# Expert-weight prefetch for the second quad of each pass: staging buffers, the engine that copies them, routing scratch placement, and the order of gather and gate/up matmuls

A Trainium2 kernel in raw Bass, reviewed for correctness before it was run.

## The reference

~~~python
import jax, jax.numpy as jnp
from jax import lax
import numpy as np
D_MODEL = 1024
BATCH = 1
SEQ = 256
DEPTH = 2
CHUNK = 64
N_A_LAYERS = DEPTH // 2
N_B_LAYERS = DEPTH - N_A_LAYERS
HEAD_DIM = 64
SB_HEADS = D_MODEL // HEAD_DIM
SB_BLOCK = 128
SW_Q_HEADS = D_MODEL // HEAD_DIM
SW_KV_HEADS = max(1, SW_Q_HEADS // 8)
SW_WINDOW = 128
SW_WINDOW_CHUNKS = SW_WINDOW // CHUNK
ROPE_THETA = 10000.0
N_GROUPS = 4
EXPERTS_PER_GROUP = 8
TOP_K_IN_GROUP = 2
EXPERT_FF = D_MODEL // 2
RMS_EPS = 1e-6
NEG_INF = -1e30
kernel_name = "yoco_stickbreak_swa_sink_hmoe"
def rms_norm(x, g):
    xf = x.astype(jnp.float32)
    y = xf * lax.rsqrt(jnp.mean(xf * xf, axis=-1, keepdims=True) + RMS_EPS)
    return (y * g.astype(jnp.float32)).astype(x.dtype)
def rope(x, pos):
    half = HEAD_DIM // 2
    inv = ROPE_THETA ** (-jnp.arange(half, dtype=jnp.float32) / half)
    ang = pos.astype(jnp.float32)[:, None] * inv[None, :]
    cos = jnp.cos(ang)[None, :, None, :]
    sin = jnp.sin(ang)[None, :, None, :]
    xf = x.astype(jnp.float32)
    x1, x2 = xf[..., :half], xf[..., half:]
    out = jnp.concatenate([x1 * cos - x2 * sin, x2 * cos + x1 * sin], axis=-1)
    return out.astype(x.dtype)
def stick_breaking_attention(q, k, v):
    B, S, H, Dh = q.shape
    nb = S // SB_BLOCK
    scale = Dh ** -0.5
    qb = q.reshape(B, nb, SB_BLOCK, H, Dh).transpose(1, 0, 3, 2, 4)
    kpos = jnp.arange(S)
    def block(args):
        qi, bi = args
        z = jnp.einsum('bhqd,bkhd->bhqk', qi, k, preferred_element_type=jnp.float32) * scale
        qpos = bi * SB_BLOCK + jnp.arange(SB_BLOCK)
        causal = kpos[None, :] < qpos[:, None]
        log_beta = jax.nn.log_sigmoid(z)
        log_1m_beta = jnp.where(causal, jax.nn.log_sigmoid(-z), 0.0)
        shifted = jnp.pad(log_1m_beta[..., 1:], ((0, 0), (0, 0), (0, 0), (0, 1)))
        tail = lax.cumsum(shifted, axis=3, reverse=True)
        w = jnp.where(causal, jnp.exp(log_beta + tail), 0.0)
        return jnp.einsum('bhqk,bkhd->bqhd', w.astype(v.dtype), v)
    out = lax.map(block, (qb, jnp.arange(nb)))
    return out.transpose(1, 0, 2, 3, 4).reshape(B, S, H, Dh)
def sliding_window_sink_attention(q, k, v, sinks):
    B, S, Hq, Dh = q.shape
    Hkv = k.shape[2]
    G = Hq // Hkv
    nc = S // CHUNK
    scale = Dh ** -0.5
    qc = q.reshape(B, nc, CHUNK, Hkv, G, Dh)
    def band(t):
        tc = t.reshape(B, nc, CHUNK, Hkv, Dh)
        pieces = [jnp.pad(tc, ((0, 0), (j, 0), (0, 0), (0, 0), (0, 0)))[:, :nc]
                  for j in reversed(range(SW_WINDOW_CHUNKS))]
        return jnp.concatenate(pieces, axis=2)
    kb, vb = band(k), band(v)
    s = jnp.einsum('bcqhgd,bckhd->bchgqk', qc, kb, preferred_element_type=jnp.float32) * scale
    key_chunk_offset = jnp.repeat(jnp.arange(SW_WINDOW_CHUNKS - 1, -1, -1), CHUNK)
    valid = (jnp.arange(nc)[:, None] - key_chunk_offset[None, :]) >= 0
    s = jnp.where(valid[None, :, None, None, None, :], s, NEG_INF)
    sink = sinks.astype(jnp.float32).reshape(Hkv, G)[None, None, :, :, None, None]
    m = jnp.maximum(jnp.max(s, axis=-1, keepdims=True), sink)
    p = jnp.exp(s - m)
    p = p / (jnp.sum(p, axis=-1, keepdims=True) + jnp.exp(sink - m))
    o = jnp.einsum('bchgqk,bckhd->bcqhgd', p.astype(v.dtype), vb)
    return o.reshape(B, S, Hq, Dh)
def hierarchical_moe(x, w_group, b_group, w_router, b_router, w_gate, w_up, w_down):
    B, S, D = x.shape
    xt = x.reshape(B * S, D)
    group_logits = (xt @ w_group).astype(jnp.float32) + b_group.astype(jnp.float32)
    group_probs = jax.nn.softmax(group_logits, axis=-1)
    g_top_p, g_idx = lax.top_k(group_probs, 1)
    group_onehot = jax.nn.one_hot(g_idx[:, 0], N_GROUPS, dtype=jnp.float32)
    expert_logits = jnp.einsum('td,dge->tge', xt, w_router).astype(jnp.float32) + b_router.astype(jnp.float32)
    sel_logits = jnp.einsum('tge,tg->te', expert_logits, group_onehot)
    e_probs = jax.nn.softmax(sel_logits, axis=-1)
    e_top_p, e_idx = lax.top_k(e_probs, TOP_K_IN_GROUP)
    e_top_p = e_top_p / jnp.sum(e_top_p, axis=-1, keepdims=True)
    weights = g_top_p * e_top_p
    exp_w = jnp.sum(jax.nn.one_hot(e_idx, EXPERTS_PER_GROUP, dtype=jnp.float32) * weights[..., None], axis=1)
    combine = (group_onehot[:, :, None] * exp_w[:, None, :]).astype(x.dtype)
    y = jnp.zeros_like(xt)
    for g in range(N_GROUPS):
        h = jax.nn.silu(jnp.einsum('td,edf->tef', xt, w_gate[g])) * jnp.einsum('td,edf->tef', xt, w_up[g])
        y = y + jnp.einsum('tef,efd->td', h * combine[:, g, :, None], w_down[g])
    return y.reshape(B, S, D)
def setup_inputs(seed: int = 0) -> dict:
    key = jax.random.key(seed)
    ks = jax.random.split(key, 20)
    f32 = jnp.float32
    D, NA, NB, L = D_MODEL, N_A_LAYERS, N_B_LAYERS, DEPTH
    G, Eg, F = N_GROUPS, EXPERTS_PER_GROUP, EXPERT_FF
    def nrm(k, shape, scale):
        return jax.random.normal(k, shape, f32) * scale
    def gain(k, shape):
        return 1.0 + 0.02 * jax.random.normal(k, shape, f32)
    sb_w = SB_HEADS * HEAD_DIM
    q_w = SW_Q_HEADS * HEAD_DIM
    kv_w = 2 * SW_KV_HEADS * HEAD_DIM
    return {
        "x": jax.random.normal(ks[0], (BATCH, SEQ, D), f32),
        "a_norm": gain(ks[1], (NA, D)),
        "a_w_qkv": nrm(ks[2], (NA, D, 3 * sb_w), D ** -0.5),
        "a_w_o": nrm(ks[3], (NA, sb_w, D), sb_w ** -0.5),
        "kv_norm": gain(ks[4], (D,)),
        "kv_w": nrm(ks[5], (D, kv_w), D ** -0.5),
        "b_norm": gain(ks[6], (NB, D)),
        "b_w_q": nrm(ks[7], (NB, D, q_w), D ** -0.5),
        "b_sinks": nrm(ks[8], (NB, SW_Q_HEADS), 0.5),
        "b_w_o": nrm(ks[9], (NB, q_w, D), q_w ** -0.5),
        "ffn_norm": gain(ks[10], (L, D)),
        "moe_w_group": nrm(ks[11], (L, D, G), D ** -0.5),
        "moe_b_group": nrm(ks[12], (L, G), 0.01),
        "moe_w_router": nrm(ks[13], (L, D, G, Eg), D ** -0.5),
        "moe_b_router": nrm(ks[14], (L, G, Eg), 0.01),
        "moe_w_gate": nrm(ks[15], (L, G, Eg, D, F), D ** -0.5),
        "moe_w_up": nrm(ks[16], (L, G, Eg, D, F), D ** -0.5),
        "moe_w_down": nrm(ks[17], (L, G, Eg, F, D), F ** -0.5),
        "final_norm": gain(ks[18], (D,)),
    }
def reference(x, a_norm, a_w_qkv, a_w_o, kv_norm, kv_w, b_norm, b_w_q, b_sinks, b_w_o,
              ffn_norm, moe_w_group, moe_b_group, moe_w_router, moe_b_router,
              moe_w_gate, moe_w_up, moe_w_down, final_norm):
    B, S, D = x.shape
    pos = jnp.arange(S, dtype=jnp.int32)
    h = x
    k_shared = None
    v_shared = None
    for layer in range(DEPTH):
        if layer < N_A_LAYERS:
            i = layer
            qkv = rms_norm(h, a_norm[i]) @ a_w_qkv[i]
            q, k, v = jnp.split(qkv, 3, axis=-1)
            shp = (B, S, SB_HEADS, HEAD_DIM)
            o = stick_breaking_attention(q.reshape(shp), k.reshape(shp), v.reshape(shp))
            h = h + o.reshape(B, S, SB_HEADS * HEAD_DIM) @ a_w_o[i]
        else:
            i = layer - N_A_LAYERS
            if i == 0:
                kv = rms_norm(h, kv_norm) @ kv_w
                k_s, v_s = jnp.split(kv, 2, axis=-1)
                k_shared = rope(k_s.reshape(B, S, SW_KV_HEADS, HEAD_DIM), pos)
                v_shared = v_s.reshape(B, S, SW_KV_HEADS, HEAD_DIM)
            q = rope((rms_norm(h, b_norm[i]) @ b_w_q[i]).reshape(B, S, SW_Q_HEADS, HEAD_DIM), pos)
            o = sliding_window_sink_attention(q, k_shared, v_shared, b_sinks[i])
            h = h + o.reshape(B, S, SW_Q_HEADS * HEAD_DIM) @ b_w_o[i]
        h = h + hierarchical_moe(rms_norm(h, ffn_norm[layer]), moe_w_group[layer], moe_b_group[layer],
                                 moe_w_router[layer], moe_b_router[layer], moe_w_gate[layer],
                                 moe_w_up[layer], moe_w_down[layer])
    return rms_norm(h, final_norm)
_drawn_inputs = setup_inputs
def setup_inputs(seed=0):
    import zlib
    import numpy as np
    out = dict(_drawn_inputs(seed))
    spreads = {}
    factors = {'kv_norm': 3.284,
     'b_norm': 7.267,
     'b_sinks': 8.0,
     'moe_b_router': 3.561,
     'final_norm': 2.909}
    for name, (base, spread) in spreads.items():
        noise = np.random.default_rng([zlib.crc32(name.encode()), seed]).standard_normal(out[name].shape)
        drawn = base * np.exp(spread * noise) if base else spread * noise
        out[name] = __import__('jax').numpy.asarray(drawn.astype(out[name].dtype))
    for name, factor in factors.items():
        out[name] = (out[name] * factor).astype(out[name].dtype)
    return out
~~~

## The kernel before

This version passed the check below.

Parts that the change does not touch are left out, as marked.

~~~python
from contextlib import ExitStack
import numpy as np
import concourse.bass as bass
from concourse import mybir
F32 = mybir.dt.float32
BF16 = mybir.dt.bfloat16
I32 = mybir.dt.int32
U32 = mybir.dt.uint32
ALU = mybir.AluOpType
ACT = mybir.ActivationFunctionType
AX = mybir.AxisListType
P = 128
SEQ, D = 256, 1024
T = SEQ // P
KD = D // P
DH = 64
HEADS = D // DH
PAIRS = HEADS // 2
KVH = 2
CHUNK = 64
NCH = SEQ // CHUNK
NG, NE = 4, 8
EXP = NG * NE
NPAD = 8
NLOG = NPAD + EXP
FF = D // 2
CAP = 32
QUAD = P // CAP
RING = 12
SLOT = 4096
NQ = EXP // QUAD
SLOTS_QUAD = 3 * QUAD
N_A, N_B = 8, 5
WARM_START = 3
FIRST_BLOCKS = ((0, 1), (1, 2), (2, 4), (4, 8))
WARM_LAST = (3, 3, 0)
EPS = 1e-6
OTHER_GROUP = -1.0e30
FAR = 10000.0
SCALE = DH ** -0.5
N_THR = SEQ // CAP - 1
N_GAIN = 5
A_ID = 0
A_GAIN = A_ID + P
A_REST = A_GAIN + N_GAIN * KD
A_IOTA = A_REST
A_THR = A_IOTA + CAP
A_ROUTER = A_THR + 8
A_FOLD = A_ROUTER + 2 * KD * NLOG
A_BIAS = A_FOLD + NLOG
N_FIXED = A_BIAS + 2 * NLOG
A_TRI = N_FIXED
N_TRI = 5 * P
A_ROPE = A_TRI + N_TRI
C_COS, C_SIN, C_SINK = 0, T * DH, 2 * T * DH
N_ROPE = C_SINK + PAIRS
N_SMALL = A_ROPE + N_ROPE
SCR_A, SCR_B = 4, 2
FIRST_AT = 6
A_AT = (None, 9, 0, 1, 2, 3, 6, 7)
B_AT = (10, 8, 9, 0, 1)
MOE_AT = ((10, 11, 8, 9, 0, 1, 2, 3, 4, 5, 6, 7), (4, 5, 6, 7, 10, 11, 8, 9, 2, 3, 0, 1))
LOADS = [(0, 1), (1, 1), (2, 2), (4, 2), (6, 2), (8, 1), (9, 1), (10, 1), (11, 1)]
LAPS_FEW = range(2, NQ - 1)
LOADS_FEW = [(0, 4), (4, 4), (8, 4)]
LOADS_SECOND = [(0, 1), (1, 1), (2, 1), (3, 1)] + LOADS[3:]
# ... lines 67 to 156 left out
def build(nc, x, first_in_, small_in, w_a, w_moe0, w_b, w_moe1, final_norm, out):
    w_moe = (w_moe0, w_moe1)
    ctx = ExitStack()
    with ctx:
        def sb(name, shape, dt=F32):
            return ctx.enter_context(nc.sbuf_tensor(name, shape, dt))
        def sem(name):
            return ctx.enter_context(nc.semaphore(name))
# ... lines 165 to 181 left out
        ps = ctx.enter_context(nc.psum_tensor("ps", [P, 8, 512], F32))
# ... lines 183 to 189 left out
        xg = xT[:, 0:KD // 2, :].rearrange("p k n -> p (k n)").rearrange("p (k n) -> p k n", k=KD)
        def cutter(flat, size):
            at = [0]
            def cut(n):
# ... lines 194 to 212 left out
        gain_a = stage[:, 0:KD]
        cut = cutter(ring[:, SCR_B:SCR_B + 2, :].rearrange("p b n -> p (b n)"), 2 * SLOT)
        q_rows = cut(T * D).rearrange("p (t n) -> p t n", t=T)
        kdup = cut(KVH * SEQ).rearrange("p (h k) -> p h k", h=KVH)
# ... lines 217 to 222 left out
        kr = pB[:, 0, 0:4, :].rearrange("p m k -> p (m k)").rearrange("p (r n) -> p r n", r=2)
        k2 = oT[:, 0:2, :].rearrange("p t n -> p (t n)").rearrange(
            "p (t h a d) -> p t h a d", t=T, h=KVH, a=2)
        ropes = oT[:, 2:6, :].rearrange("p t n -> p (t n)").rearrange("p (b n) -> p b n", b=2)
        pT = xT[:, :, :].rearrange("p k n -> p (k n)").rearrange(
            "p (b m n) -> p b m n", b=2, m=PAIRS)
        flat_o = oT[:, :, :].rearrange("p k n -> p (k n)")
        cut = cutter(flat_o, KD * SEQ)
        selg = cut(T * QUAD * CAP).rearrange("p (t n) -> p t n", t=T)
        selT = cut(2 * T * P).rearrange("p (x t n) -> p x t n", x=2, t=T)
        yq = cut(D // 4)
        lgT = flat_o[:, T * QUAD * CAP:T * QUAD * CAP + T * P].rearrange("p (t n) -> p t n", t=T)
        tiny = cutter(flat_o[:, D:2 * D], D)
        logit = tiny(T * NLOG).rearrange("p (t n) -> p t n", t=T)
        gtop8 = tiny(T * 8).rearrange("p (t n) -> p t n", t=T)
        etop8 = tiny(T * 8).rearrange("p (t n) -> p t n", t=T)
        gne = tiny(T * NG).rearrange("p (t n) -> p t n", t=T)
        gexp = tiny(T * NG).rearrange("p (t n) -> p t n", t=T)
        gsum = tiny(T)
        oh = tiny(2 * T * EXP).rearrange("p (r t n) -> p r t n", r=2, t=T)
        among = tiny(T * EXP).rearrange("p (t n) -> p t n", t=T)
        e2 = tiny(T)
        w12 = tiny(2 * T).rearrange("p (r t) -> p r t", r=2)
        thr = tiny(8)
        ahead = xT[:, KD // 2:KD, :].rearrange("p k n -> p (k n)")
        fgain = ring[:, MOE_AT[1][0], 0:D]
        flat_x = xT[:, :, :].rearrange("p k n -> p (k n)").rearrange("p (t n) -> p t n", t=T)
        acc = ps[:, 0:4, :].rearrange("p c (t n) -> p t c n", t=T)
        B_ROW = 3
        B_GU, B_Y, B_HT, B_SEL = 4, 5, 6, 7
        B_XG = (B_SEL, B_Y)
        B_LOGIT = (4, 7)
        B_KV = 3
        first_in = [sem(f"first_in{i}") for i in range(len(FIRST_BLOCKS))]
        gained = sem("gained")
        diag_done = sem("diag_done")
        rstd_row = sem("rstd_row")
        normed = sem("normed")
        landed = [sem(f"landed{i}") for i in range(RING)]
        many_landed = [[sem(f"many_landed{l}{j}") for j in range(3)] for l in range(2)]
        half_landed = sem("half_landed")
        most_landed = sem("most_landed")
        first_landed = sem("first_landed")
        gu_first = sem("gu_first")
        gu_third = sem("gu_third")
        second_in = [sem(f"second_in{l}") for l in range(2)]
        ahead_in = [sem(f"ahead_in{l}") for l in range(2)]
        ahead_copied = [sem(f"ahead_copied{l}") for l in range(2)]
        freed = sem("freed")
        x_in = [sem(f"x_in{t}") for t in range(T)]
        const_in = sem("const_in")
        params_in = sem("params_in")
        tri_in = sem("tri_in")
        rope_in = sem("rope_in")
        prepared = sem("prepared")
        fgain_in = sem("fgain_in")
        zeroed = sem("zeroed")
        squared = sem("squared")
        var_done = sem("var_done")
        rstd_done = sem("rstd_done")
# ... lines 283 to 350 left out
        WO_BANKS = ((0, 1, 2, 3), (7, 2, 3, 7))
        SIGNAL = [[MOE_AT[l][s0] for s0, n in LOADS for _ in range(n)] for l in range(2)]
        PER = [[int(b in SIGNAL[l]) for b in range(RING)] for l in range(2)]
        IN_A = [A_AT.count(b) for b in range(RING)]
        IN_B = [B_AT.count(b) for b in range(RING)]
        def slot(b):
            return ring[:, b, :]
        def wait_a(eng, i):
# ... lines 359 to 380 left out
        def sums_stand(eng, its):
            eng.wait_ge(summed, its * QUAD)
        def passes(eng, layer, before, quad, begin=None, laps=None):
            def quads(r):
                if laps:
# ... lines 386 to 400 left out
        def _(sp_):
            def load(b, src, its=0, used=0, n=SLOT):
                if isinstance(its, int):
                    if its * SLOTS_QUAD + used:
                        sp_.wait_ge(freed, its * SLOTS_QUAD + used)
                else:
                    sp_.wait_ge(freed, its * SLOTS_QUAD + used)
                sp_.dma_start(slot(b)[:, 0:n], src[:, 0:n]).then_inc(landed[b], 16)
            for i in range(len(FIRST_BLOCKS)):
                c0, c1 = first_offsets(i)
# ... lines 411 to 423 left out
            def load_layer(layer, before):
                def source(g, s, n):
                    lap = w_moe[layer][bass.ds(g, 1)]
                    return lap[:, P * SLOT * s:P * SLOT * (s + n)].rearrange("a (p n) -> (a p) n", p=P)
                def issue_many(g, its, s, n):
                    src = source(g, s, n)
                    sp_.wait_ge(freed, its * SLOTS_QUAD + (layer * RING + s + n))
                    b = min(MOE_AT[layer][s:s + n])
                    sp_.dma_start(ring[:, b:b + n, :].rearrange("p b n -> p (b n)"), src
                                  ).then_inc(many_landed[layer][s // 4], 16)
                def tell(s, count):
                    sp_.wait_ge(many_landed[layer][s // 4], count)
                    for b in dict.fromkeys(SIGNAL[layer][s:s + 4]):
                        sp_.sem_inc(landed[b], 16)
                    if s == 0:
                        sp_.sem_inc(first_landed, 16)
                    if s + 4 == SLOTS_QUAD:
                        sp_.sem_inc(half_landed, 16)
                        sp_.sem_inc(most_landed, 16)
                def load_few(g, its, count, last_told):
                    issue_many(g, its, 0, 4)
                    if last_told is not None:
                        tell(8, last_told)
                    issue_many(g, its, 4, 4)
                    tell(0, count)
                    issue_many(g, its, 8, 4)
                    tell(4, count)
                def laps(r):
                    def at(g):
                        lit = sp_.snap(r * NQ + g)
                        return sp_.snap(lit + before)
                    seen = sp_.snap(r * (16 * len(LAPS_FEW)))
                    load_quad(0, at(0), False)
                    load_second(1, at(1), sp_.snap(r * 80 + 80), sp_.snap(r + 1))
                    first = LAPS_FEW[0]
                    load_few(first, at(first), seen + 16, None)
                    with nc.Fori(0, len(LAPS_FEW) - 1, engines=[sp_.engine]) as i:
                        g, count = sp_.snap(i + (first + 1)), sp_.snap(seen + i * 16)
                        load_few(g, at(g), count + 32, count + 16)
                    after = LAPS_FEW[-1] + 1
                    load_quad(after, at(after), True, sp_.snap(seen + 16 * len(LAPS_FEW)))
                    for g in range(after + 1, NQ):
                        load_quad(g, at(g), True)
                def load_second(g, its, second, copied):
                    half = SLOT // 2
                    place = [slot(MOE_AT[layer][s]) for s in range(4)]
                    src = [source(g, s, 1) for s in range(4)]
                    taken = its * SLOTS_QUAD + layer * RING
                    block = SLOT // 4
                    sp_.wait_ge(half_psum, T * (layer + 1))
                    sp_.dma_start(ahead, src[0][:, 0:block]).then_inc(ahead_in[layer], 16)
                    sp_.wait_ge(gu_first, its)
                    sp_.dma_start(place[0][:, block:half], src[0][:, block:half]).then_inc(second_in[layer], 16)
                    sp_.wait_ge(freed, taken + 1)
                    sp_.dma_start(place[0][:, half:], src[0][:, half:]).then_inc(landed[MOE_AT[layer][0]], 16)
                    sp_.wait_ge(gu_third, its)
                    sp_.dma_start(place[1][:, 0:half], src[1][:, 0:half]).then_inc(second_in[layer], 16)
                    sp_.wait_ge(freed, taken + 2)
                    sp_.dma_start(place[1][:, half:], src[1][:, half:]).then_inc(second_in[layer], 16)
                    for s in (2, 3):
                        sp_.wait_ge(freed, taken + (s + 1))
                        sp_.dma_start(place[s], src[s]).then_inc(second_in[layer], 16)
                    for s, n in LOADS_SECOND[4:]:
                        b = MOE_AT[layer][s]
                        sp_.wait_ge(freed, taken + (s + n))
                        if s == SLOTS_QUAD - 1:
                            last = source(g, s, n)
                            m, r = slice(half, 3 * SLOT // 4), slice(3 * SLOT // 4, SLOT)
                            sp_.dma_start(slot(b)[:, 0:half], last[:, 0:half]).then_inc(half_landed, 16)
                            sp_.dma_start(slot(b)[:, m], last[:, m]).then_inc(most_landed, 16)
                            sp_.dma_start(slot(b)[:, r], last[:, r]).then_inc(landed[b], 16)
                        else:
                            sp_.dma_start(ring[:, b:b + n, :].rearrange("p b n -> p (b n)"), source(g, s, n)
                                          ).then_inc(landed[b], 16)
                        if s == 4:
                            sp_.wait_ge(second_in[layer], second)
                            for told in (1, 2):
                                sp_.sem_inc(landed[MOE_AT[layer][told]], 16)
                            sp_.wait_ge(ahead_copied[layer], copied)
                            sp_.sem_inc(first_landed, 16)
                def load_quad(g, its, early, last_told=None):
                    for s, n in LOADS:
                        src = source(g, s, n)
                        b, r = MOE_AT[layer][s], slice(0, SLOT)
                        if s == 2 and last_told is not None:
                            tell(8, last_told)
                        if s == 0:
                            r = slice(SLOT // 2, SLOT)
                            if early:
                                sp_.wait_ge(gu_first, its)
                            else:
                                sp_.wait_ge(freed, its * SLOTS_QUAD + (layer * RING + 1))
                            sp_.dma_start(slot(b)[:, 0:SLOT // 2], src[:, 0:SLOT // 2]).then_inc(first_landed, 16)
                        sp_.wait_ge(freed, its * SLOTS_QUAD + (layer * RING + s + n))
                        if n == 2:
                            sp_.dma_start(ring[:, b:b + n, :].rearrange("p b n -> p (b n)"), src
                                          ).then_inc(landed[b], 16)
                            continue
                        if s == SLOTS_QUAD - 1:
                            m, r = slice(SLOT // 2, 3 * SLOT // 4), slice(3 * SLOT // 4, SLOT)
                            sp_.dma_start(slot(b)[:, 0:SLOT // 2], src[:, 0:SLOT // 2]).then_inc(half_landed, 16)
                            sp_.dma_start(slot(b)[:, m], src[:, m]).then_inc(most_landed, 16)
                        sp_.dma_start(slot(b)[:, r], src[:, r]).then_inc(landed[b], 16)
                return passes(sp_, layer, before, load_quad, None, laps)
            n1 = load_layer(0, 0)
            its = sp_.snap(n1 * NQ)
            for i in range(N_B):
                load(B_AT[i], w_b[i], its, MOE_AT[0].index(B_AT[i]) + 1, KD * 256 if i == 0 else SLOT)
                if i == 2:
                    sp_.wait_ge(freed, its * SLOTS_QUAD + MOE_AT[0].index(SCR_B + 1) + 1)
                    sp_.dma_start(angles_sinks, small_in[:, A_ROPE:N_SMALL]).then_inc(rope_in, 16)
            n2 = load_layer(1, its)
            sp_.wait_ge(freed, sp_.snap((n1 + n2) * NQ) * SLOTS_QUAD + RING + 1)
            sp_.dma_start(fgain, bc(final_norm.rearrange("(a n) -> a n", a=1), 0, P)
                          ).then_inc(fgain_in, 16)
# ... lines 539 to 542 left out
            sp_.wait_ge(stored, 16 * 2 * T)
        @block.gpsimd
        def _(pool):
            for _ in range(RING - N_A - 1):
                pool.sem_inc(freed, 1)
            nc.gpsimd.memset(expo[:, :], -0.5)
            nc.gpsimd.memset(one[:, :], 1.0)
            nc.gpsimd.memset(leave[:, :, 0:P + 1:P], 0.0)
            nc.gpsimd.memset(qT[:, :, :], 0.0).then_inc(zeroed, 1)
            pool.wait_ge(zeroed, 1)
            def norm(n):
                for t in range(T):
                    pool.wait_ge(squared, T * n + t + 1)
                    one = slice(t, t + 1)
                    nc.gpsimd.tensor_scalar(ss[:, 1, one], ss[:, 0, one], 1.0 / D, EPS, ALU.mult, ALU.add
                                            ).then_inc(var_done, 1)
                    pool.wait_ge(var_done, T * n + t + 1)
                    nc.gpsimd.tensor_tensor(ss[:, 2, one], ss[:, 1, one], expo[:, :],
                                            ALU.pow).then_inc(rstd_done, 1)
            def free(done, count):
                pool.wait_ge(done, count)
                pool.sem_inc(freed, 1)
            def free_experts(layer, before):
                pool.wait_ge(counted, layer + 1)
                nc.gpsimd.tensor_copy(npass[:, layer:layer + 1], cnt[:, 1:2]).then_inc(routed, 1)
                def free_quad(g, it, lit):
                    for e in range(QUAD):
                        for done in (gu_half, gu_psum, y_psum):
                            free(done, it * QUAD + (e + 1))
                return passes(pool, layer, before, free_quad)
            norm(0)
            free(v_psum, 4)
            for i in range(4):
                free(qk_psum, 2 * (i + 1))
            pool.wait_ge(params_in, 16)
            for l, gi in enumerate((1, 4)):
                nc.gpsimd.tensor_tensor(wr[:, l, :, :], wr[:, l, :, :],
                                        bc(gain[:, gi, :].unsqueeze(2), 2, NLOG), ALU.mult)
            pool.wait_ge(tri_in, 16)
            nc.gpsimd.tensor_copy(counting[:, 0, :], strict)
            nc.gpsimd.tensor_scalar(counting[:, 1, :], nones, -1.0, None, ALU.mult).then_inc(prepared, 1)
            pool.wait_ge(prepared, 1)
            for i in range(2):
                free(o_psum, PAIRS)
            for i in range(2):
                free(wo_psum, 3 + i)
            norm(1)
            n1 = free_experts(0, 0)
            norm(2)
            for _ in range(RING - N_B - 3):
                pool.sem_inc(freed, 1)
            for _ in range(2):
                free(kv_psum, 1)
            for i in range(4):
                t, half = i // 2, i % 2
                pool.wait_ge(rope_dve, i + 1)
                r = q_rows[:, t, 512 * half:512 * (half + 1)]
                nc.gpsimd.tensor_tensor(r, r, ropes[:, half, :], ALU.add).then_inc(rope_done, 1)
                if i == 1:
                    pool.wait_ge(kv_done, 1)
                    nc.gpsimd.memset(pB[:, 0, :, CHUNK:2 * CHUNK], 0.0).then_inc(zeroed, 1)
                if t == T - 1:
                    free(q_psum, i + 1)
# ... lines 606 to 613 left out
        def _(act):
            after_attention = ps[:, 5:7, :].rearrange("p b n -> p (b n)")
            def square(n, t, its=None):
# ... lines 617 to 627 left out
                nc.scalar.activation(unread, rows, ACT.Square,
                                     accum_out=ss[:, 0, t:t + 1]).then_inc(squared, 1)
            def store_transposed(n, t, gains, done=xt_act):
                act.wait_ge(xt_psum, T * (n - 1) + t + 1)
                for gi, dst in gains:
# ... lines 633 to 636 left out
                    for k in range(4):
                        last = nc.scalar.activation(dst[:, k, P * t:P * (t + 1)], src[:, k, :], ACT.Copy,
                                                    scale=gain[:, gi, k:k + 1])
                last.then_inc(done, 1)
            nc.scalar.memzero(idx8[:, 0, 0, 0:1]).then_inc(y_act, 1)
            for t in range(T):
# ... lines 643 to 649 left out
            for i in range(PAIRS + 2):
# ... lines 651 to 664 left out
                if 0 <= i - 2 < PAIRS:
# ... lines 666 to 669 left out
                    nc.scalar.activation(wA[:, m % 2, :, :], ps[:, 4:6, 0:3 * P], ACT.Copy
                                         ).then_inc(wt_done, 1)
            def moe(layer, before):
                gi = 1 + 3 * layer
                square(1 + 2 * layer, 0)
# ... lines 675 to 679 left out
                act.wait_ge(gsub_done, 2 * layer + 2)
                nc.scalar.activation(e2, e2, ACT.Exp).then_inc(gexp_done, 1)
                def quad(g, it, lit):
                    for k in range(KD):
# ... lines 684 to 686 left out
                    for e in range(QUAD):
                        b = e % 2
                        if e % 2:
                            act.wait_ge(selt_psum, it * (QUAD // 2) + (e // 2 + 1))
                            nc.scalar.activation(selT.rearrange("p x t n -> p (x t n)"), ps[:, B_SEL, :],
                                                 ACT.Copy).then_inc(selt_done, 1)
                        act.wait_ge(gu_psum, it * QUAD + (e + 1))
                        nc.scalar.activation(sil[:, b, :], ps[:, B_GU, 0:P], ACT.Silu
                                             ).then_inc(silu_done, 1)
                        act.wait_ge(y_psum, it * QUAD + (e + 1))
                        nc.scalar.activation(yq, ps[:, B_Y, 0:D // 4], ACT.Copy).then_inc(y_act, 1)
                return passes(act, layer, before, quad)
# ... lines 699 to 746 left out
            n2 = moe(1, its)
            act.wait_ge(selg_done, act.snap((n1 + n2) * NQ) + 2)
            for t in range(T):
                square(4, t, act.snap((n1 + n2) * NQ))
        @block.vector
        def _(dve):
# ... lines 753 to 761 left out
            V = nc.vector
            def store_transposed(n, gains, done=xt_dve):
                for t in range(T):
                    dve.wait_ge(xt_psum, T * (n - 1) + t + 1)
                    for gi, dst in gains:
# ... lines 767 to 770 left out
                        else:
                            last = V.tensor_tensor(d, src, bc(gain[:, gi, 4:8].unsqueeze(2), 2, P), ALU.mult)
                    last.then_inc(done, 1)
            V.memset(cnt[:, :], 0.0)
            for i, (k0, k1) in enumerate(FIRST_BLOCKS):
# ... lines 776 to 827 left out
            def add_attention(layer, i):
                r = slice(512 * (i % 2), 512 * (i % 2 + 1))
                dve.wait_ge(wo_psum, 4 * layer + i + 1)
                V.tensor_tensor(h[:, i // 2, r], h[:, i // 2, r], ps[:, WO_BANKS[layer][i], :], ALU.add
                                ).then_inc(h_done, 1)
# ... lines 833 to 891 left out
            def share(layer):
                link(V.reciprocal(w12[:, 0, :], w12[:, 0, :]))
                shares = mark(V.tensor_tensor(w12[:, 1, :], w12[:, 0, :], e2, ALU.mult))
                fullest = mark(V.reduce_max(cnt[:, 0:1], ps[:, B_HT, 0:EXP], AX.X))
                dve.wait_ge(vchain, shares)
                for r in range(2):
                    last = V.tensor_tensor(oh[:, r, :, :], oh[:, r, :, :],
                                           spread(w12[:, r, :].unsqueeze(2), EXP), ALU.mult)
                weighted = mark(last)
                dve.wait_ge(vchain, fullest)
                V.tensor_scalar(thr[:, 0:N_THR], par[:, A_THR:A_THR + N_THR], cnt[:, 0:1], 1.0,
                                ALU.is_lt, ALU.add, accum_out=cnt[:, 1:2]).then_inc(counted, 1)
                dve.wait_ge(vchain, weighted)
                link(V.tensor_tensor(tokw[:, :, :], oh[:, 0, :, :], oh[:, 1, :, :], ALU.add))
            def moe(layer, before):
                store_transposed(1 + 2 * layer, [(None, xT)])
                route(layer)
                def by_expert(rows):
                    return rows.rearrange("p (e s) -> p e s", e=QUAD)
                def chosen_rows(cols):
                    for t in range(T):
                        last = V.tensor_tensor(by_expert(selg[:, t, :]), bc(iota.unsqueeze(1), 1, QUAD),
                                               bc(rank[:, t, cols].unsqueeze(2), 2, CAP), ALU.is_equal)
                    return last
                def select(cols, chosen):
                    chosen_rows(cols).then_inc(sel_done, 1)
                    dve.wait_ge(sel_done, chosen)
                    for t in range(T):
                        last = V.tensor_scalar(selg[:, t, :], selg[:, t, :], ss[:, 2, t:t + 1], None,
                                               ALU.mult)
                    last.then_inc(selg_done, 1)
                select(slice(0, QUAD), 1 if layer == 0 else dve.snap(before * 2 + 2))
                share(layer)
                def begin(r):
                    V.tensor_scalar(rank[:, :, EXP:EXP + QUAD], rank[:, :, 0:QUAD], float(-CAP), None, ALU.add)
                    landed_now, read_now = dve.snap(r * 16 + 16), dve.snap(r * NQ + before + 1)
                    dve.wait_ge(ahead_in[layer], landed_now)
                    dve.wait_ge(gu_first, read_now)
                    V.tensor_copy(slot(MOE_AT[layer][0])[:, 0:SLOT // 4], ahead).then_inc(ahead_copied[layer], 1)
                def quad(g, it, lit):
                    cols = bass.ds(g * QUAD, QUAD)
                    dve.wait_ge(xg_psum, it * KD + KD)
                    chosen_rows(cols).then_inc(sel_done, 1)
                    dve.wait_ge(sel_done, it * 2 + (2 + layer))
                    for t in range(T):
                        last = V.tensor_tensor(by_expert(selg[:, t, :]), by_expert(selg[:, t, :]),
                                               bc(tokw[:, t, cols].unsqueeze(2), 2, CAP), ALU.mult)
                    last.then_inc(selw_done, 1)
                    V.tensor_scalar(rank[:, :, cols], rank[:, :, cols], float(-CAP), None, ALU.add)
                    for e in range(QUAD):
                        b = e % 2
# ... lines 943 to 947 left out
                    select(bass.ds(g * QUAD + QUAD, QUAD), it * 2 + (3 + layer))
                return passes(dve, layer, before, quad, begin)
            n1 = moe(0, 0)
            its = dve.snap(n1 * NQ)
            for t in range(T):
                sums_stand(dve, its)
                V.tensor_copy(quarters(h, t, 1), acc[:, t, 2:4, :]).then_inc(added[t], 1)
            store_transposed(2, [(2, xTkv)], xkv_dve)
            store_transposed(2, [(3, xT)])
            def rope(dst, src, tmp, t, nh):
                hd = DH // 2
                for o, i, c0, c in ((dst, src, C_COS, slice(0, DH)),
                                    (tmp[:, :, 0:hd], src[:, :, hd:DH], C_SIN, slice(0, hd)),
                                    (tmp[:, :, hd:DH], src[:, :, 0:hd], C_SIN, slice(hd, DH))):
# ... lines 962 to 1055 left out
        def _(pe):
            MM = nc.tensor.matmul
# ... lines 1058 to 1099 left out
            def project_out(layer, i, its=None, m0=0, m1=KD):
# ... lines 1101 to 1109 left out
                if m1 == KD:
                    last.then_inc(wo_psum, 1)
            for i in range(PAIRS + 3):
                if i < PAIRS:
# ... lines 1114 to 1117 left out
                    for j, stored in enumerate((qt_stored, kt_stored)):
                        if m:
                            pe.wait_ge(stored, m)
                        for k in range(KD):
                            c0 = 256 * j + P * (m % 2)
                            last = MM(ps[:, j, 0:SEQ], w[:, k, c0:c0 + P], xT[:, k, :],
                                      start=k == 0, stop=k == KD - 1)
                        last.then_inc(qk_psum if j else q_psum_a, 1)
                if i == PAIRS:
                    pe.wait_ge(o_done, 4)
# ... lines 1128 to 1185 left out
            def moe(layer, before):
# ... lines 1187 to 1227 left out
                def quad(g, it, lit):
                    pe.wait_ge(selg_done, it + (1 + layer))
                    def gather(ks):
                        for k in ks:
                            if k >= 2:
                                pe.wait_ge(xg_done, it * KD + (k - 1))
                            for t in range(T):
                                last = MM(ps[:, B_XG[k % 2], 0:QUAD * CAP], h[:, t, P * k:P * (k + 1)],
                                          selg[:, t, :], start=t == 0, stop=t == T - 1)
                            last.then_inc(xg_psum, 1)
                    def gate_up(e, half, k0=0, k1=4):
                        s = 3 * e + half
                        if s == 0 and k0 == 0:
                            pe.wait_ge(first_landed, it * 16 + 16)
                        elif s != 1 or k0 == 0:
                            wait_m(pe, layer, s, before, lit)
                        w = slot(MOE_AT[layer][s]).rearrange("p (k u f) -> p k u f", k=4, u=2)
                        for k in range(k0, k1):
                            kk = 4 * half + k
                            if e == 0:
                                pe.wait_ge(xg_done, it * KD + (kk + 1))
                            for j in range(4):
                                last = MM(ps[CAP * j:CAP * (j + 1), B_GU, 0:2 * P].rearrange(
                                              "p (u f) -> p u f", u=2),
                                          xg[:, kk, CAP * e:CAP * (e + 1)],
                                          w[:, k, :, P * j:P * (j + 1)],
                                          start=kk == 0, stop=kk == KD - 1, skip_group_check=True)
                        if k1 < 4:
                            last.then_inc(gu_third if half else gu_first, 1)
                        else:
                            last.then_inc(gu_psum if half else gu_half, 1)
                    def keep_warm(e, i):
                        if e == QUAD - 1:
                            warm(B_HT, WARM_LAST[i])
                    gather(range(3))
                    gate_up(0, 0, 0, 2)
                    gather(range(3, 4))
                    gate_up(0, 0, 2, 4)
                    gather(range(KD // 2, KD))
                    def transpose_shares(e0):
                        pe.wait_ge(selw_done, it + 1)
                        for x in range(2):
                            for t in range(T):
                                at = P * (T * x + t)
                                for c in range(4):
                                    last = MM(ps[CAP * c:CAP * (c + 1), B_SEL, at:at + P],
                                              selg[:, t, CAP * (e0 + x):CAP * (e0 + x + 1)], ident,
                                              start=True, stop=True, skip_group_check=True)
                        last.then_inc(selt_psum, 1)
                    for e in range(QUAD):
                        b = e % 2
                        if e % 2:
                            transpose_shares(e - 1)
                        if e:
                            keep_warm(e, 0)
                            gate_up(e, 0)
                            keep_warm(e, 1)
                        if e:
                            gate_up(e, 1)
                            combine(it, e - 1)
                        else:
                            gate_up(0, 1, 0, 2)
                            gate_up(0, 1, 2, 4)
                        pe.wait_ge(ht_done, it * QUAD + (e + 1))
                        pe.wait_ge(y_act, it * QUAD + (e + 1))
                        keep_warm(e, 2)
                        if e == QUAD - 1:
                            pe.wait_ge(half_landed, it * 16 + 16)
                        else:
                            wait_m(pe, layer, 3 * e + 2, before, lit)
                        w = slot(MOE_AT[layer][3 * e + 2]).rearrange("p (j n) -> p j n", j=4)
                        for j in range(4):
                            if e == QUAD - 1 and j == 2:
                                pe.wait_ge(most_landed, it * 16 + 16)
                            if e == QUAD - 1 and j == 3:
                                wait_m(pe, layer, 3 * e + 2, before, lit)
                            for c in range(4):
                                last = MM(ps[CAP * c:CAP * (c + 1), B_Y, 0:256],
                                          hT[:, b, CAP * j:CAP * (j + 1)],
                                          w[:, j, 256 * c:256 * (c + 1)],
                                          start=j == 0, stop=j == 3, skip_group_check=True)
                        last.then_inc(y_psum, 1)
                    combine(it, QUAD - 1)
                return passes(pe, layer, before, quad)
            n1 = moe(0, 0)
            its = pe.snap(n1 * NQ)
            transpose_rows(2)
            def project_q(i, k0=0, k1=KD):
                t, half = i // 2, i % 2
                if k0 == 0:
                    wait_b(pe, 1 + half, its)
                if k0 == 0 and i >= 2:
                    pe.wait_ge(rope_dve, i - 1)
                w = slot(B_AT[1 + half]).rearrange("p (k n) -> p k n", k=KD)
# ... lines 1322 to 1431 left out
def kernel(**inputs):
# ... lines 1433 to 1448 left out
    args = [nc.dram_tensor(n, a.shape, mybir.dt.from_np(a.dtype), kind="ExternalInput").ap()
            for n, a in arrays.items()]
    args.append(nc.dram_tensor("out_0", (1, SEQ, D), F32, kind="ExternalOutput").ap())
# ... lines 1452 to 1455 left out
~~~

## The change

The first half of the second quad's first weight slot is now prefetched whole into two staging blocks, `ahead` in `xT` and `further` in `oT`. GpSimd copies both into the ring slot as soon as the first quad has read that half. The routing scratch that used to sit in `oT` moves to the dead first half of `xT`, and the pieces needed after the first selection go into the dead `lgT` area. SP waits on the PE semaphores directly for the next three reuses, and PE starts the second gate/up half of expert 0 before its last gather.

~~~diff
--- before.py
+++ after.py
@@ -231,21 +231,23 @@
         selg = cut(T * QUAD * CAP).rearrange("p (t n) -> p t n", t=T)
         selT = cut(2 * T * P).rearrange("p (x t n) -> p x t n", x=2, t=T)
         yq = cut(D // 4)
         lgT = flat_o[:, T * QUAD * CAP:T * QUAD * CAP + T * P].rearrange("p (t n) -> p t n", t=T)
-        tiny = cutter(flat_o[:, D:2 * D], D)
+        tiny = cutter(xT[:, 0:KD // 2, :].rearrange("p k n -> p (k n)"), D)
+        shares = cutter(flat_o[:, T * QUAD * CAP:T * QUAD * CAP + T * P], T * P)
         logit = tiny(T * NLOG).rearrange("p (t n) -> p t n", t=T)
         gtop8 = tiny(T * 8).rearrange("p (t n) -> p t n", t=T)
         etop8 = tiny(T * 8).rearrange("p (t n) -> p t n", t=T)
         gne = tiny(T * NG).rearrange("p (t n) -> p t n", t=T)
         gexp = tiny(T * NG).rearrange("p (t n) -> p t n", t=T)
         gsum = tiny(T)
-        oh = tiny(2 * T * EXP).rearrange("p (r t n) -> p r t n", r=2, t=T)
+        oh = shares(2 * T * EXP).rearrange("p (r t n) -> p r t n", r=2, t=T)
         among = tiny(T * EXP).rearrange("p (t n) -> p t n", t=T)
-        e2 = tiny(T)
-        w12 = tiny(2 * T).rearrange("p (r t) -> p r t", r=2)
-        thr = tiny(8)
+        e2 = shares(T)
+        w12 = shares(2 * T).rearrange("p (r t) -> p r t", r=2)
+        thr = shares(8)
         ahead = xT[:, KD // 2:KD, :].rearrange("p k n -> p (k n)")
+        further = flat_o[:, D:2 * D]
         fgain = ring[:, MOE_AT[1][0], 0:D]
         flat_x = xT[:, :, :].rearrange("p k n -> p (k n)").rearrange("p (t n) -> p t n", t=T)
         acc = ps[:, 0:4, :].rearrange("p c (t n) -> p t c n", t=T)
         B_ROW = 3
@@ -263,11 +265,12 @@
         half_landed = sem("half_landed")
         most_landed = sem("most_landed")
         first_landed = sem("first_landed")
         gu_first = sem("gu_first")
-        gu_third = sem("gu_third")
+        place_read = sem("place_read")
         second_in = [sem(f"second_in{l}") for l in range(2)]
         ahead_in = [sem(f"ahead_in{l}") for l in range(2)]
+        further_in = [sem(f"further_in{l}") for l in range(2)]
         ahead_copied = [sem(f"ahead_copied{l}") for l in range(2)]
         freed = sem("freed")
         x_in = [sem(f"x_in{t}") for t in range(T)]
         const_in = sem("const_in")
@@ -453,9 +456,9 @@
                         lit = sp_.snap(r * NQ + g)
                         return sp_.snap(lit + before)
                     seen = sp_.snap(r * (16 * len(LAPS_FEW)))
                     load_quad(0, at(0), False)
-                    load_second(1, at(1), sp_.snap(r * 80 + 80), sp_.snap(r + 1))
+                    load_second(1, at(1), sp_.snap(r * 48 + 48), sp_.snap(r * 2 + 2))
                     first = LAPS_FEW[0]
                     load_few(first, at(first), seen + 16, None)
                     with nc.Fori(0, len(LAPS_FEW) - 1, engines=[sp_.engine]) as i:
                         g, count = sp_.snap(i + (first + 1)), sp_.snap(seen + i * 16)
@@ -469,21 +472,20 @@
                     place = [slot(MOE_AT[layer][s]) for s in range(4)]
                     src = [source(g, s, 1) for s in range(4)]
                     taken = its * SLOTS_QUAD + layer * RING
                     block = SLOT // 4
+                    sp_.wait_ge(wo_psum, 4 * (layer + 1))
+                    sp_.dma_start(further, src[0][:, block:half]).then_inc(further_in[layer], 16)
                     sp_.wait_ge(half_psum, T * (layer + 1))
                     sp_.dma_start(ahead, src[0][:, 0:block]).then_inc(ahead_in[layer], 16)
-                    sp_.wait_ge(gu_first, its)
-                    sp_.dma_start(place[0][:, block:half], src[0][:, block:half]).then_inc(second_in[layer], 16)
-                    sp_.wait_ge(freed, taken + 1)
+                    read = sp_.snap((its - 1) * QUAD + 1)
+                    sp_.wait_ge(gu_half, read)
                     sp_.dma_start(place[0][:, half:], src[0][:, half:]).then_inc(landed[MOE_AT[layer][0]], 16)
-                    sp_.wait_ge(gu_third, its)
-                    sp_.dma_start(place[1][:, 0:half], src[1][:, 0:half]).then_inc(second_in[layer], 16)
-                    sp_.wait_ge(freed, taken + 2)
-                    sp_.dma_start(place[1][:, half:], src[1][:, half:]).then_inc(second_in[layer], 16)
-                    for s in (2, 3):
-                        sp_.wait_ge(freed, taken + (s + 1))
+                    for s, done in ((1, gu_psum), (2, y_psum)):
+                        sp_.wait_ge(done, read)
                         sp_.dma_start(place[s], src[s]).then_inc(second_in[layer], 16)
+                    sp_.wait_ge(freed, taken + 4)
+                    sp_.dma_start(place[3], src[3]).then_inc(second_in[layer], 16)
                     for s, n in LOADS_SECOND[4:]:
                         b = MOE_AT[layer][s]
                         sp_.wait_ge(freed, taken + (s + n))
                         if s == SLOTS_QUAD - 1:
@@ -496,12 +498,12 @@
                             sp_.dma_start(ring[:, b:b + n, :].rearrange("p b n -> p (b n)"), source(g, s, n)
                                           ).then_inc(landed[b], 16)
                         if s == 4:
                             sp_.wait_ge(second_in[layer], second)
+                            sp_.wait_ge(ahead_copied[layer], copied)
+                            sp_.sem_inc(first_landed, 16)
                             for told in (1, 2):
                                 sp_.sem_inc(landed[MOE_AT[layer][told]], 16)
-                            sp_.wait_ge(ahead_copied[layer], copied)
-                            sp_.sem_inc(first_landed, 16)
                 def load_quad(g, its, early, last_told=None):
                     for s, n in LOADS:
                         src = source(g, s, n)
                         b, r = MOE_AT[layer][s], slice(0, SLOT)
@@ -568,9 +570,18 @@
                 def free_quad(g, it, lit):
                     for e in range(QUAD):
                         for done in (gu_half, gu_psum, y_psum):
                             free(done, it * QUAD + (e + 1))
-                return passes(pool, layer, before, free_quad)
+                def begin(r):
+                    landed_now, read_now = pool.snap(r * 16 + 16), pool.snap(r * NQ + before + 1)
+                    for i, (block_in, read, block) in enumerate(((ahead_in, gu_first, ahead),
+                                                                 (further_in, gu_first, further))):
+                        pool.wait_ge(block_in[layer], landed_now)
+                        pool.wait_ge(read, read_now)
+                        pool.sem_inc(place_read, 1)
+                        nc.gpsimd.tensor_copy(slot(MOE_AT[layer][0])[:, SLOT // 4 * i:SLOT // 4 * (i + 1)], block
+                                              ).then_inc(ahead_copied[layer], 1)
+                return passes(pool, layer, before, free_quad, begin)
             norm(0)
             free(v_psum, 4)
             for i in range(4):
                 free(qk_psum, 2 * (i + 1))
@@ -923,12 +934,8 @@
                 select(slice(0, QUAD), 1 if layer == 0 else dve.snap(before * 2 + 2))
                 share(layer)
                 def begin(r):
                     V.tensor_scalar(rank[:, :, EXP:EXP + QUAD], rank[:, :, 0:QUAD], float(-CAP), None, ALU.add)
-                    landed_now, read_now = dve.snap(r * 16 + 16), dve.snap(r * NQ + before + 1)
-                    dve.wait_ge(ahead_in[layer], landed_now)
-                    dve.wait_ge(gu_first, read_now)
-                    V.tensor_copy(slot(MOE_AT[layer][0])[:, 0:SLOT // 4], ahead).then_inc(ahead_copied[layer], 1)
                 def quad(g, it, lit):
                     cols = bass.ds(g * QUAD, QUAD)
                     dve.wait_ge(xg_psum, it * KD + KD)
                     chosen_rows(cols).then_inc(sel_done, 1)
@@ -1251,20 +1258,23 @@
                                               "p (u f) -> p u f", u=2),
                                           xg[:, kk, CAP * e:CAP * (e + 1)],
                                           w[:, k, :, P * j:P * (j + 1)],
                                           start=kk == 0, stop=kk == KD - 1, skip_group_check=True)
-                        if k1 < 4:
-                            last.then_inc(gu_third if half else gu_first, 1)
-                        else:
+                        if k1 < 4 and half == 0:
+                            last.then_inc(gu_first, 1)
+                        elif k1 == 4:
                             last.then_inc(gu_psum if half else gu_half, 1)
                     def keep_warm(e, i):
                         if e == QUAD - 1:
                             warm(B_HT, WARM_LAST[i])
                     gather(range(3))
                     gate_up(0, 0, 0, 2)
                     gather(range(3, 4))
                     gate_up(0, 0, 2, 4)
-                    gather(range(KD // 2, KD))
+                    gather(range(KD // 2, KD - 1))
+                    gate_up(0, 1, 0, 2)
+                    gather(range(KD - 1, KD))
+                    gate_up(0, 1, 2, 4)
                     def transpose_shares(e0):
                         pe.wait_ge(selw_done, it + 1)
                         for x in range(2):
                             for t in range(T):
@@ -1284,11 +1294,8 @@
                             keep_warm(e, 1)
                         if e:
                             gate_up(e, 1)
                             combine(it, e - 1)
-                        else:
-                            gate_up(0, 1, 0, 2)
-                            gate_up(0, 1, 2, 4)
                         pe.wait_ge(ht_done, it * QUAD + (e + 1))
                         pe.wait_ge(y_act, it * QUAD + (e + 1))
                         keep_warm(e, 2)
                         if e == QUAD - 1:
~~~

## The check

The check is the build for the chip, then a run in the instruction-level simulator with its race detector on. The run must end, and the outputs must be finite and agree with the reference within bounds. The ways it can end:

A. it passes
B. a data race: two accesses to the same memory (SBUF, PSUM or DRAM) that nothing orders, a PSUM bank conflict among them
C. a semaphore race: a wait that different increments can meet, or an increment or clear that is not ordered with a wait and can change what the wait sees
D. deadlock or hang: instructions wait on each other for ever, whether the build finds the cycle, the simulator stops, or the run times out
E. NaN or inf turns up in an output or on the way
F. wrong values: finite, but they differ from the reference by more than the check allows
G. a read of memory that was never written or still holds another tile's data, or an access out of bounds
H. the build refuses the kernel: no space, an operand or instruction that the hardware rules do not allow, or a check of the builder such as low-precision accumulation
I. the chip stops the program with an error

## The review, before the run

**Routing scratch in `xT`.** This place deserves the least trust, because `tiny` now lies under both the router's input and `xg`.
- The cuts are `logit` 0–79, `gtop8` 80–95, `etop8` 96–111, `gne` 112–119, `gexp` 120–127, `gsum` 128–129 and `among` 130–193. All fall in the k = 0 row of `xT`.
- `logit` for token tile 0 touches only tile 0's columns, so a router matmul still reading tile 1 is not disturbed. The pieces above column 128 should need both tiles' logits; `route` is not shown.
- ACT writes `xg` over this area only after `xg_psum`. PE raises that after `pe.wait_ge(selg_done, it + (1 + layer))`, and DVE raises `selg_done` inside `select`.
- After `select`, DVE runs `share`, which reads `w12`, `e2`, `oh`, `cnt`, `par` and `ps`, and writes `w12`, `oh`, `cnt`, `thr` and `tokw`. None of these is in `tiny`. `gsum` must be consumed inside `route`, since `share` opens with the reciprocal of a `w12` already formed.

**`shares` over `lgT` and `selT`.** It uses 128 + 2 + 4 + 8 = 142 of 256 columns. `oh` and `e2` derive from logits that PE computed from `lgT`, so `lgT` has been read by then. ACT writes `selT` only after `selt_psum`, which follows `selw_done`, which DVE raises after `share`. Safe. The local `shares` in `share` shadows the cutter harmlessly.

**`further` = `flat_o[:, D:2D]`.** `selg`, `selT` and `yq` fill 256 + 512 + 256 = 1024 columns, exactly the first D, so no visible buffer shares this region during the MoE. `sp_.wait_ge(wo_psum, 4 * (layer + 1))` covers every PE read of `oT`. In pass r+1 the DMA comes after SP's wait for `ahead_copied` at 2r+2, so the earlier copy has finished. The later `ropes` writes are ordered through `first_landed`, PE and `summed`.

**Slot 0 of quad 1.** Each k occupies 1024 columns, and `gate_up(0, 0, 0, 2)` reads 0–2047 before raising `gu_first`. Both GpSimd copies wait for that. The upper half is refilled after `gu_half` reaches `(its-1)*4+1`, which is expert 0's second step. The two writers touch disjoint columns. PE reads the lower half only after `first_landed`, which SP raises after both copies.

**Slots 1 to 3.** `gu_psum` and `y_psum` at the same count release slots 1 and 2. Slot 3 waits for `freed` at `taken + 4`. `second_in` receives three increments of 16, matching `r * 48 + 48`. `ahead_copied` receives two per pass, matching `r * 2 + 2`. `landed` increments follow the previous quad's waits.

**Deadlock.** GpSimd now blocks in `begin` before it frees anything. It needs `ahead_in`, `further_in` and quad 0's `gu_first`.
- SP issues both DMAs after `load_quad(0)`, whose `freed` waits are met by frees made before `begin`: the attention slots for r = 0, the previous pass otherwise.
- SP's waits on `gu_half`, `gu_psum` and `y_psum` bypass GpSimd. The first `freed` wait comes after both staging DMAs are issued. No cycle.

**Reordered PE work.** `gate_up(0,1,0,2)` needs `xg_done` at 6 of 8, and gathers 4 and 5 precede it. Gather 7 writes bank 5 after `xg_done` ≥ 6, so k = 5 has been evacuated. Gate/up stays in bank 4. DVE's `xg_psum` wait at 8 comes later, but nothing PE needs before gather 7 depends on it. Slot 1 arrival depends only on earlier quads. `gu_first` still rises once per quad, and `gu_psum` and `gu_half` four times each.

**Smaller points.** `place_read` is incremented and never waited on in the visible code, which is harmless. `gu_third` has no visible user left. DVE's `begin` keeps the `rank` update, and before its reader DVE waits on `sel_done`, which its own later `chosen_rows` raises. GpSimd touches only SBUF here, and the Trainium skill's "GPSIMD Engine Reference" page lists `tensor_copy` among its operations. Matmul arithmetic keeps its accumulation order.

What stays open is hidden code: `route`, `passes`, `warm`, and the discarded output of `square`, which appears to use PSUM banks 5–6 after attention.

Chances: A 85%, B 6%, C 1%, D 3%, E 1%, F 2%, G 1%, H 1%, I 0%.

Forecast: A

## The result

The version passed the check. It also gave the right result on a Trainium2 chip.

## Which parts matter

Each of these was run through the same check:

- the change without its part at lines 500 to 572 (from `for told in (1, 2):`) of the kernel before: deadlocked ("DeadlockException: Deadlock detected! / simulate(): machine quiescent with 6 timeline(s) still parked — deadlock: /   core 0 I-1045: parked on SemWait { wait: SyncWait { sync_type: semaphore, id: 206, ant_name: Some("xg_psum"), wait_mode: sem_ge_reg, wait_value: None, wait_reg: Some("Activation_tmp_1042") }, receive_overhead_ns: 8 }")

## Why

**The copy and its counter.** The run with a part left out decides this place. That run lacked the hunk around `for told in (1, 2):` and the GpSimd `begin`, and it deadlocked with Activation parked on `xg_psum`.

Without `begin`, nothing in the printed code increments `ahead_copied`, because the change also deletes the DVE copy. SP still waits on `ahead_copied[layer]` for `r * 2 + 2` before `sp_.sem_inc(first_landed, 16)`. In code order, PE issues `gather(range(3))`, then `gate_up(0, 0, 0, 2)`, which waits on `first_landed`, and only then `gather(range(3, 4))`. PE would stop there in the second quad with later `xg_psum` increments still unissued. Activation waits for PE, PE for SP, and SP for a copy that no engine makes.

The message fits this chain, but it prints one parked timeline of six and no wait value, so the trip and the middle links come from the code. With `begin` present, two copies per pass meet `r * 2 + 2`.

**GpSimd blocks before it frees.** `begin` waits for both staging blocks and for `gu_first`. SP issues both staging DMAs before any `freed` wait in `load_second`. In the first pass of layer 0, the first quad's waits need at most 12 frees, and GpSimd makes 3 + 1 + 4 + 2 + 2 = 12 before `free_experts`. A `freed` wait of `taken + 1` placed above the `further` DMA would close a cycle: SP would wait for a free that GpSimd makes only after `begin`, and `begin` would wait for that DMA (not run).

**Reuse of slots 0 to 2.** SP waits on `gu_half`, `gu_psum` and `y_psum` at `read`, which is `(its - 1) * QUAD + 1`: expert 0 of the quad before. PE raises these after its last read of each slot. `second_in` gets three increments of 16, matching `r * 48 + 48`. Keeping the old 80 would have left SP waiting for ever on the first pass (not run).

**Scratch under `xg`.** ACT may overwrite the first half of `xT` once PE gathers, and PE gathers after `selg_done`. DVE raises that in `select` and runs `share` afterwards. What `share` still needs from the routing scratch (`oh`, `e2`, `w12`) therefore sits in the `shares` cutter, with `thr`. Leaving `oh` in `tiny` would let ACT's `xg` writes race with `share` (not run). The `shares` area lies under the start of `selT`, which ACT writes only after `selt_psum`; PE raises that after `selw_done`, which DVE raises after `share`.

**`further`.** `selg`, `selT` and `yq` take 256 + 512 + 256 columns, so columns D to 2D are free once the routing scratch has left. `sp_.wait_ge(wo_psum, 4 * (layer + 1))` holds the DMA until the attention output has been read.

**Order on PE.** `gate_up(0, 1, 0, 2)` reads chunks 4 and 5 and waits for `xg_done` up to 6. Gathers 4, 5 and 6 come first. Placed before gather 5, it would wait for a chunk that PE had not yet gathered (not run). Gather 7 writes bank 5 while the gate/up sum stays open in bank 4, so its `start` cannot clear that sum's bits; the Trainium skill's "PSUM — Partial Sum Buffer" page puts that clearing per bank and quadrant.

**Not settled.** The part left out joins the copies with SP's reordered announcements, so nothing shows whether the reordering matters alone. `place_read` has no visible waiter, and no run shows its effect. The orderings inside `route`, `passes` and `square` rest on the clean pass.

## On a chip

A simulator pass leaves open whether GpSimd's software cores keep these orders on silicon: the Trainium skill's "GPSIMD Engine Reference" page says consecutive Pool instructions are no barrier between cores. By the code, the two copies write disjoint columns and neither reads the other's output. The chip run gave the right result, but it measures no margin.

## The review in hindsight

The review forecast A and was right. Its deadlock paragraph turns on a step that the code bears out: "The first `freed` wait comes after both staging DMAs are issued. No cycle." Its count "`ahead_copied` receives two per pass, matching `r * 2 + 2`" names the handshake whose loss deadlocked the run with a part left out.

One step was asserted without numbers: that the first quad's `freed` waits are met by frees made before `begin`. For layer 0 the printed loops give 3 + 1 + 4 + 2 + 2 = 12, which is what the last load of that quad needs, so the claim holds with nothing to spare. For layer 1, some of the frees stand in lines left out above.

It gave the least trust to the scratch under `xg`, where the check found no race.

## What to carry to other kernels

When a copy moves to another engine, find who still raises the semaphore that announced it: without the new producer, the run deadlocked with an engine several waits downstream of the missing increment parked. When the new engine also frees ring slots, check that nothing it waits for depends on a free that it makes later. Recount each threshold against the increments of one whole pass.
